# A change to a kernel

A Trainium2 kernel in Tile for eight cores. Each change is traced through the code before it is run; then its result is given, and at the end why.

## The inputs

From the reference program:

~~~python
D_MODEL = 1024
BATCH = 1
SEQ = 256
DEPTH = 4
CHUNK = 64
N_MIXERS = 3
N_RET = (DEPTH + 2) // 3
N_CONV = (DEPTH + 1) // 3
N_SB = DEPTH // 3
RET_HEADS = 4
RET_DK = D_MODEL // RET_HEADS
RET_DV = 2 * D_MODEL // RET_HEADS
ROPE_BASE = 10000.0
CONV_WIDTH = 31
SB_HEADS = 16
SB_DH = D_MODEL // SB_HEADS
SB_BLOCK = 128
D_FF = 4 * D_MODEL
EPS = 1e-6
kernel_name = "hybrid_ret_conv_stickbreak_trunk"
_drawn_inputs = setup_float32
def setup_float32(seed: int = 0) -> dict:
    key = jax.random.key(0)
    ks = iter(jax.random.split(key, 32))
    f32 = jnp.float32
    def nrm(shape, scale):
        return jax.random.normal(next(ks), shape, f32) * scale
    def gain(shape):
        return 1.0 + 0.02 * jax.random.normal(next(ks), shape, f32)
    D = D_MODEL
    return {
        "x": jax.random.normal(next(ks), (BATCH, SEQ, D), f32),
        "norm_mix": gain((DEPTH, D)),
        "norm_ffn": gain((DEPTH, D)),
        "ret_w_in": nrm((N_RET, D, 6 * D), D ** -0.5),
        "ret_q_norm": gain((N_RET, RET_DK)),
        "ret_k_norm": gain((N_RET, RET_DK)),
        "ret_gn_w": gain((N_RET, 2 * D)),
        "ret_gn_b": nrm((N_RET, 2 * D), 0.01),
        "ret_w_out": nrm((N_RET, 2 * D, D), (2 * D) ** -0.5),
        "conv_pw1_w": nrm((N_CONV, D, 2 * D), D ** -0.5),
        "conv_pw1_b": nrm((N_CONV, 2 * D), 0.01),
        "conv_dw_w": nrm((N_CONV, CONV_WIDTH, D), CONV_WIDTH ** -0.5),
        "conv_dw_b": nrm((N_CONV, D), 0.01),
        "conv_ln_w": gain((N_CONV, D)),
        "conv_ln_b": nrm((N_CONV, D), 0.01),
        "conv_pw2_w": nrm((N_CONV, D, D), D ** -0.5),
        "conv_pw2_b": nrm((N_CONV, D), 0.01),
        "sb_w_in": nrm((N_SB, D, 3 * D), D ** -0.5),
        "sb_q_norm": gain((N_SB, SB_DH)),
        "sb_k_norm": gain((N_SB, SB_DH)),
        "sb_w_out": nrm((N_SB, D, D), D ** -0.5),
        "ffn_w1": nrm((DEPTH, D, D_FF), D ** -0.5),
        "ffn_w2": nrm((DEPTH, D_FF, D), D_FF ** -0.5),
        "final_norm": gain((D,)),
    }
def setup_float32(seed=0):
    import zlib
    import numpy as np
    out = dict(_drawn_inputs(seed))
    spreads = {}
    factors = {'ret_q_norm': 3.941,
     'ret_k_norm': 3.81,
     'ret_gn_w': 3.886,
     'ret_gn_b': 7.832,
     'conv_pw1_b': 8.0,
     'conv_dw_b': 5.859,
     'conv_ln_w': 5.426,
     'conv_ln_b': 8.0,
     'conv_pw2_b': 7.444,
     'sb_q_norm': 28.374,
     'sb_k_norm': 27.884,
     'final_norm': 8.431}
    for name, (base, spread) in spreads.items():
        noise = np.random.default_rng([zlib.crc32(name.encode()), seed]).standard_normal(out[name].shape)
        drawn = base * np.exp(spread * noise) if base else spread * noise
        out[name] = __import__('jax').numpy.asarray(drawn.astype(out[name].dtype))
    for name, factor in factors.items():
        out[name] = (out[name] * factor).astype(out[name].dtype)
    return out
def setup_inputs():
    return {k: jnp.asarray(v).astype(jnp.bfloat16) for k, v in setup_float32(0).items()}
~~~

## The kernel

This version passes the check below. Parts that the changes do not touch are left out, as marked.

~~~python
import numpy as np
import ml_dtypes
from concourse import mybir
import concourse.bass as bass
AX = ("core_a", "core_b", "hbm")
AF = mybir.ActivationFunctionType
ALU = mybir.AluOpType
F32 = mybir.dt.float32
F16 = mybir.dt.float16
BF = mybir.dt.bfloat16
EPS = 1e-6
T = 128
ALLCORES = [list(range(8))]
# ... lines 14 to 29 left out
    }
def _consts():
    i128 = np.eye(128, dtype=np.float32)
    blk = np.zeros((128, 128), np.float32)
    blk[:64, :64] = 1.0
    blk[64:, 64:] = 1.0
    t = np.arange(128)
    neg = np.where(t[None, :] < t[:, None], 0.0, -1e9).astype(np.float32)
    cb = np.concatenate([i128, neg, blk], 1).astype(ml_dtypes.bfloat16)
    half = 128
    inv = 10000.0 ** (-np.arange(half, dtype=np.float64) / half)
# ... lines 41 to 66 stand in the diff
    with ExitStack() as es:
        wp = es.enter_context(tc.sbuf_pool(name="wp", bufs=1))
        cp = es.enter_context(tc.sbuf_pool(name="cp", bufs=1))
        xp = es.enter_context(tc.sbuf_pool(name="xp", bufs=1))
        tp = es.enter_context(tc.sbuf_pool(name="tp", bufs=2))
        pp = es.enter_context(tc.psum_pool(name="pp", bufs=1))
        def ps_mm(name):
            return pp.tile([128, 512], F32, name=name, tag="mm", bufs=5)
        def ps_sm(name):
            return pp.tile([128, 512], F32, name=name, tag="sm", bufs=3)
        def tmp(shape, dt, name, tag, bufs=2):
            return tp.tile(shape, dt, name=name, tag=tag, bufs=bufs)
        x_d = ins["x"]
        paced = []
        def dma(o, i, pace=0):
            d = nc.sync.dma_start(out=o, in_=i)
            if pace and len(paced) >= pace:
                tc.add_manual_dep(
                    d.ins,
                    paced[-pace].ins.name,
                    mybir.DependencyInfo(mybir.DependencyClass.Sync, mybir.DependencyReason.DATA),
                    reason="bound the loads in flight",
                )
            paced.append(d)
            return d
        def wload(shape, src, name, tag=None, bufs=1, pieces=1, pace=0):
            t = wp.tile(shape, BF, name=name, tag=tag or name, bufs=bufs)
            k = shape[1]
            for p in range(pieces):
                a, b = p * k // pieces, (p + 1) * k // pieces
                dma(t[:, a:b, :], src[:, a:b, :], pace)
            return t
        def kp(ap):
            return ap.rearrange("(k p) n -> p k n", p=128)
        W = {}
        def ld_ret(j, n, pace=0):
            wi = ins["ret_w_in"]
            if n == "o":
# ... lines 105 to 111 stand in the diff
            W["2", l] = wload([128, 4, 1024], kp(ins["ffn_w2"][l]), f"w2_{l}", "w2", bufs=2, pieces=4, pace=pace)
        xin = [cp.tile([128, 1024], BF, name=f"xin{s}") for s in range(2)]
        cb = cp.tile([128, 384], BF, name="cb")
        ch = cp.tile([128, 640], F16, name="ch")
# ... lines 116 to 136 stand in the diff
            (0, 4, ins["norm_mix"][:, bass.ds(pid * 128, 128)]),
            (4, 8, ins["norm_ffn"][:, :]),
            (8, 9, ins["final_norm"][:].rearrange("(a b) -> a b", a=1)),
            (9, 13, ins["ret_gn_w"][:, :].rearrange("j (a b) -> (j a) b", b=128)),
            (13, 17, ins["ret_gn_b"][:, :].rearrange("j (a b) -> (j a) b", b=128)),
            (17, 19, ins["ret_q_norm"][1].rearrange("(a b) -> a b", b=128)),
            (19, 21, ins["ret_k_norm"][1].rearrange("(a b) -> a b", b=128)),
        ]:
            dma(vec[a:b, :], src)
        ld_ret(0, "o")
        load_ffn(0, 3)
        rows = [
            (0, 31, ins["conv_dw_w"][0]),
            (31, 32, ins["conv_pw1_b"][:, bass.ds(pid * 128, 128)]),
            (32, 33, ins["conv_pw1_b"][:, bass.ds(pid * 128 + 1024, 128)]),
# ... lines 152 to 156 left out
        for a, b, src in rows:
            dma(vec2[a:b, :], src)
        for i, nm in enumerate(("sb_q_norm", "sb_k_norm")):
            for hh in range(2):
                dma(vec2[37 + i : 38 + i, hh * 64 : hh * 64 + 64], ins[nm][:, :])
        wi = ins["conv_pw1_w"]
        W["cg"] = wload([128, 8, 128], kp(wi[0, :, bass.ds(pid * 128 + 1024, 128)]), "wcg", pieces=2, pace=3)
        W["ca"] = wload([128, 8, 128], kp(wi[0, :, bass.ds(pid * 128, 128)]), "wca", pieces=2, pace=3)
        W["c2"] = wload([128, 8, 128], kp(ins["conv_pw2_w"][0]), "wc2", pieces=2, pace=3)
        load_ffn(1, 3)
        wi = ins["sb_w_in"]
        for i, nm in enumerate("qkv"):
            W["s" + nm] = wload([128, 8, 128], kp(wi[0, :, bass.ds(pid * 128 + 1024 * i, 128)]), "ws" + nm, pieces=2, pace=3)
        W["so"] = wload([128, 1, 1024], kp(ins["sb_w_out"][0]), "wso", pace=3)
# ... lines 171 to 173 left out
        load_ffn(3, 3)
        idb, neg, blk = cb[:, 0:128], cb[:, 128:256], cb[:, 256:384]
        idh = ch[:, 0:128]
        def const(shape, dt, val, name):
            t = cp.tile(shape, dt, name=name)
            G.memset(t[:], val)
            return t
        eps_t = const([128, 1], F32, EPS, "eps_t")
        one_t = const([128, 1], F32, 1.0, "one_t")
        o8 = const([8, 128], F32, 1.0 / 1024, "o8")
# ... lines 184 to 189 stand in the diff
        def act(o, i, f, bias=0.0, scale=1.0):
            return S.activation(o, i, f, bias=bias, scale=scale)
        def bc2(ap, n):
            return ap.unsqueeze(1).to_broadcast([ap.shape[0], n, ap.shape[1]])
        vaT = cp.tile([128, 12], F32, name="vaT")
        pv = pp.tile([128, 12], BF, name="pv_a", tag="sm", bufs=3)
        PE.transpose(pv[:], vec_a[:], cb[0:12, 0:12])
        V.tensor_copy(vaT[:], pv[:])
        vT = cp.tile([128, 21], F32, name="vT")
        vT2 = cp.tile([128, 39], F32, name="vT2")
        def load_cols(dst, src, n, name):
            pv2 = pp.tile([128, n], BF, name=name, tag="sm", bufs=3)
            PE.transpose(pv2[:], src[0:n, :], cb[0:n, 0:n])
            V.tensor_copy(dst[:], pv2[:])
        def col(i):
            return vT[:, i : i + 1]
        def col2(i):
            return vT2[:, i : i + 1]
        def rot_tables(j):
            gq = [vaT[:, 8:9], vaT[:, 9:10]] if j == 0 else [col(17), col(18)]
            gk = [vaT[:, 10:11], vaT[:, 11:12]] if j == 0 else [col(19), col(20)]
            C = cp.tile([128, 4, 256], F16, name=f"rc{j}", tag="rc", bufs=1)
            Sn = cp.tile([128, 4, 256], F16, name=f"rs{j}", tag="rs", bufs=1)
            e = V
            for i, g in enumerate(gk + gq):
                e.tensor_scalar(C[:, i, :], ch[:, 128:384], g, None, ALU.mult)
                e.tensor_scalar(Sn[:, i, :], ch[:, 384:640], g, None, ALU.mult)
            return C, Sn
        every, part_r, ev = {}, {}, {}
        for s in range(2):
# ... lines 220 to 233 stand in the diff
        cc = es.enter_context(tc.collective(replica_groups=ALLCORES, shared_outs=dests, sems=n_sems + 8))
        n_sent = [0]
        NL = 8
        pending = []
        def settle():
            slot, src = pending.pop(0)
            cc.wait_inc(cc.sems[n_sems + slot], G.remote_dma_broadcast_local_sem_inc, acquire_for_writing=[src[:]], block_collective=True)
        def bcast(dst, src, **kw):
            if len(pending) >= NL - 2:
                settle()
            i = n_sent[0]
            n_sent[0] += 1
            inc = cc.remote_dma_broadcast_einops(dst[:], src[:], remote_sem=cc.sems[i], local_sem=cc.sems[n_sems + i % NL], **kw)
            pending.append((i % NL, src))
            cc.wait_inc(cc.sems[i], inc, acquire=[dst[:]])
        def allgather(n, s, src):
            bcast(every[n, s], src, repeat="R p f -> S p R f")
            return every[n, s]
        def alltoall(n, s, src):
# ... lines 253 to 259 stand in the diff
        def rowbc(e, m, lhsT, name):
            p = ps_sm(name)
            PE.matmul(p[:, 0:m], lhsT, e[:], start=True, stop=True)
            return p
        def rsqrt(o, i, bias, scale, name):
            t = tmp(list(o.shape), F32, "ln_" + name, f"ln{o.shape[-1]}_{len(o.shape)}", 2)
            act(t[:], i, AF.Ln, bias=bias, scale=scale)
            act(o, t[:], AF.Exp, scale=-0.5)
        def sigmoid(x, shape, name):
            c = tmp(shape, F32, "sgc_" + name, f"sgc{len(shape)}", 2)
            act(c[:], x, AF.Exp, scale=-1.0)
            act(c[:], c[:], AF.Ln, bias=one_t[:])
            act(c[:], c[:], AF.Exp, scale=-1.0)
# ... lines 273 to 275 left out
        def set_pre(s, w, name, extra=None):
            xp_ = tmp([128, 128], F32, f"xpre_{name}{s}", f"xpre{s}", 2)
            if extra is None:
                G.tensor_scalar(xp_[:], X[s][:], w, None, ALU.mult)
            else:
                G.tensor_scalar(xp_[:], X[s][:], extra, w, ALU.add, ALU.mult)
            XP[s] = xp_
        def residual(s, ps_sum, w, name, bias=None):
            xw = tmp([128, 128], F16, f"xw_{name}{s}", f"xw{s}", 2)
            V.scalar_tensor_tensor(xw[:], ps_sum, w, XP[s][:], ALU.mult, ALU.add)
            e = allgather(name, s, xw)
            xn = tmp([128, 128], F32, f"x_{name}{s}", f"x{s}", 2)
            if bias is None:
                V.tensor_tensor(xn[:], ps_sum, X[s][:], ALU.add)
# ... lines 290 to 304 stand in the diff
            if want_b:
# ... lines 306 to 315 stand in the diff
        def mm_k(po, lhs, rhs):
            n = len(lhs)
            for i in range(n):
                PE.matmul(po, lhs[i], rhs[i], start=(i == 0), stop=(i == n - 1))
        def sum_parts(pr, name):
            p = ps_sm(name)
# ... lines 322 to 389 stand in the diff
                mm_k(psc[:, sc * 128 : (sc + 1) * 128], [kk[:, c, :] for c in range(2)], [kq[:, 2 + c, :] for c in range(2)])
            at = tmp([128, 2, 128], F16, f"at_{nm}", "at", 2)
# ... lines 392 to 440 stand in the diff
            set_pre(s, col(l + 1) if l < 3 else col(8), nm)
            tt = tmp([128, 4, 128], F16, f"tt_{nm}", "tt", 2)
            rb = None
            for h2 in range(2):
                p = ps_mm(f"pz_{nm}{h2}")
                for m in range(2):
                    mb = h2 * 2 + m
                    mm_k(p[:, m * 128 : (m + 1) * 128], [W["1", l][:, k, mb * 128 : (mb + 1) * 128] for k in range(8)], [e[:, k, :] for k in range(8)])
                if h2 == 0:
                    rb = norm_row(s, st, f"f{l}")[0]
# ... lines 451 to 487 stand in the diff
            V.tensor_tensor(msq[:], pm[:, 128:256], msq[:], ALU.subtract)
            V.tensor_scalar(msq[:], msq[:], 0.0, EPS, ALU.max, ALU.add)
            rs = tmp([128, 128], F32, f"rs_{nm}", "rsg", 2)
# ... lines 491 to 523 stand in the diff
            kn = tp.tile([128, 128], F16, name=f"kn_{nm}", tag=f"kn{s}", bufs=1)
# ... lines 525 to 539 stand in the diff
                for sc in range(s + 1):
                    d = slice(sc * 128, sc * 128 + 128)
                    PE.matmul(p[:, d], qn[hs, :], SBK[sc][hs, :], start=True, stop=(sc < s))
# ... lines 543 to 600 stand in the diff
            x0 = tmp([128, 128], F32, f"x0{s}", f"x{s}", 2)
            V.tensor_copy(x0[:], px[:])
            X[s] = x0
# ... lines 604 to 610 stand in the diff
                for c in range(4):
                    PE.transpose(pt[:, c, :], e[:, h2 * 4 + c, :], idh)
                pts.append(pt)
            pc = ps_sm(f"pfc{s}")
            PE.matmul(pc[:, 0:1], st[:], o8[:, 0:1], start=True, stop=True)
            rc = tmp([128, 1], F32, f"rcf{s}", "rcf", 2)
            rsqrt(rc[:], pc[:, 0:1], eps_t[:], 1.0, f"rcf{s}")
            for h2 in range(2):
                dst = ot[:, h2 * 512 : h2 * 512 + 512]
                srcv = pts[h2][:].rearrange("p a b -> p (a b)")
                if h2 == 0:
                    V.tensor_scalar(dst, srcv, rc[:], None, ALU.mult)
                else:
                    act(dst, srcv, AF.Copy, scale=rc[:])
            nc.sync.dma_start(out=out[0, s * 128 : (s + 1) * 128, :], in_=ot[:])
        shared = {}
        def once(key, make):
            if key not in shared:
                shared[key] = make()
            return shared[key]
        def make_diag():
            diag = cp.tile([128, 31, 128], BF, name="diag")
            for t in range(31):
                V.tensor_scalar(diag[:, t, :], idb, col2(t), None, ALU.mult)
            return diag
        def make_gq():
            gq = cp.tile([128, 1], F32, name="gq_sb")
# ... lines 638 to 650 stand in the diff
            once("cols2", lambda: load_cols(vT2, vec2, 39, "pv_c"))
            diag = once("diag", make_diag)
            yield from ffn(s, 0)
            yield from conv_layer(s, diag)
            yield from ffn(s, 1)
            yield from sb_layer(s, once("gq", make_gq))
            tabs = once("rot1", lambda: rot_tables(1))
            yield from ffn(s, 2)
            set_pre(s, col(7), f"r3{s}")
            e, st = HSTATE[s]
            yield from ret_layer(s, 3, 1, tabs, e, st)
# ... lines 662 to 677 stand in the diff
~~~

## The check

Each version is built for the chip and then run in the instruction-level simulator with its race detector on. The run must end, and the outputs must be finite and agree with the reference within bounds. A version can fail by a data race, a semaphore race, a deadlock, NaN or inf, wrong values, a read of memory that it has not written, or a refusal by the build. The simulator fills memory that was never written with NaN and refuses most reads of bytes that still belong to an earlier tile. Tile gives a tile its slot at its first write; tiles of one tag take their slots in the order in which the code first writes them, while other ready work may be reordered; a deadlock over slots is found when the kernel is built. The race detector takes semaphore waits and drains, with what follows from them, as order. Queue order serves between TensorE's matmuls and transposes, except in the row-tile case below; on another engine it does not order a compute instruction's write after an earlier compute instruction's read, whatever the distance. It also counts as data races, when nothing orders them, two engines on one PSUM bank and 32-partition quadrant, reads included; two matmuls from different row tiles of one tiling mode into one bank and quadrant; and two Pool instructions in which different Q7 cores both read or both write the same 16 partitions, the cores being counted from each operand's start partition. A wait on an engine's compute instruction covers its earlier compute instructions. Most reads of SBUF or PSUM bytes last written under another tensor's name are refused, padding included.

## Change 1, to the kernel above

~~~diff
--- before.py
+++ after.py
@@ -41,26 +41,23 @@
     ang = inv[:, None] * np.arange(256)[None, :]
     ch = np.concatenate([i128, np.cos(ang), np.sin(ang)], 1).astype(np.float16)
     dec = np.zeros((8, 128, 256), np.float32)
-    sel = np.zeros((64, 128), np.float32)
     idx = np.arange(256)
     for r in range(8):
         lg = np.log(1.0 - 2.0 ** (-5.0 - (r // 2)))
         D = np.exp(lg * np.abs(idx[:, None] - idx[None, :])) * ((idx[:, None] // 64) <= (idx[None, :] // 64)) / 16.0
         dec[r, :, 0:128] = D[0:128, 0:128]
         dec[r, :, 128:256] = D[0:128, 128:256]
-        p = r // 2 * 2
-        sel[r * 8 + p : r * 8 + p + 2, :] = 1.0 / 512
-    return cb, ch, dec.reshape(1024, 256), sel
+    return cb, ch, dec.reshape(1024, 256), i128
 def kernel(tc, ins, outs):
     nc = tc.nc
     out = outs[0]
     V, S, G, PE = nc.vector, nc.scalar, nc.gpsimd, nc.tensor
     S.preload_act_table_set("natural_log_exp_and_others")
-    cb_np, ch_np, dec_np, sel_np = _consts()
+    cb_np, ch_np, dec_np, idf_np = _consts()
     cb_d = nc.inline_tensor(cb_np, "c_bf")
     ch_d = nc.inline_tensor(ch_np, "c_fh")
     dec_d = nc.inline_tensor(dec_np, "c_dec")
-    sel_d = nc.inline_tensor(sel_np, "c_sel")
+    idf_d = nc.inline_tensor(idf_np, "c_idf")
     pid = nc.partition_id()
     head = pid // 2
     from contextlib import ExitStack
@@ -105,7 +102,14 @@
                 src = kp(ins["ret_w_out"][j])
                 W["o", j] = wload([128, 2, 1024], src, f"wo{j}", "wo", pieces=2, pace=pace)
                 return
-            off = {"q": head * 256, "k": head * 256 + 1024, "v": pid * 256 + 2048, "g": pid * 256 + 4096}[n]
+            if n == "v":
+                t = wp.tile([128, 8, 512], BF, name=f"wv{j}", tag="wv", bufs=1)
+                for h, off in enumerate((pid * 256 + 2048, head * 1024 + 2304 - pid * 256)):
+                    for a in (0, 4):
+                        dma(t[:, a : a + 4, h * 256 : h * 256 + 256], kp(wi[j, :, bass.ds(off, 256)])[:, a : a + 4, :], pace)
+                W["v", j] = t
+                return
+            off = {"q": head * 256, "k": head * 256 + 1024, "g": pid * 256 + 4096}[n]
             W[n, j] = wload([128, 8, 256], kp(wi[j, :, bass.ds(off, 256)]), f"w{n}{j}", f"w{n}", pieces=2, pace=pace)
         def load_ffn(l, pace):
             W["1", l] = wload([128, 8, 512], kp(ins["ffn_w1"][l]), f"w1_{l}", "w1", bufs=3, pieces=4, pace=pace)
@@ -116,21 +120,21 @@
         vec_a = cp.tile([12, 128], BF, name="vec_a")
         xs_in = cp.tile([128, 2, 128], BF, name="xs_in")
         dec = cp.tile([128, 256], F32, name="dec")
-        sel = cp.tile([8, 128], F32, name="sel")
+        idf = cp.tile([128, 128], F32, name="idf")
         vec = cp.tile([24, 128], BF, name="vec")
         vec2 = cp.tile([40, 128], BF, name="vec2")
         dma(xin[0][:], x_d[0, 0:128, :])
+        dma(cb[:], cb_d[:, :])
         dma(vec_a[0:8, :], ins["norm_mix"][0].rearrange("(a b) -> a b", b=128))
         dma(vec_a[8:10, :], ins["ret_q_norm"][0].rearrange("(a b) -> a b", b=128))
         dma(vec_a[10:12, :], ins["ret_k_norm"][0].rearrange("(a b) -> a b", b=128))
+        dma(idf[:], idf_d[:, :])
         dma(ch[:], ch_d[:, :])
         dma(xin[1][:], x_d[0, 128:256, :])
-        dma(cb[:], cb_d[:, :])
         ld_ret(0, "k")
         ld_ret(0, "q")
         ld_ret(0, "v")
         dma(dec[:], dec_d[bass.ds(pid * 128, 128), :])
-        dma(sel[:], sel_d[bass.ds(pid * 8, 8), :])
         dma(xs_in[:], x_d[0, :, bass.ds(pid * 128, 128)].rearrange("(s p) c -> p s c", p=128))
         ld_ret(0, "g")
         for a, b, src in [
@@ -184,6 +188,8 @@
         onec = const([128, 1], BF, 1.0, "onec")
         onech = const([128, 1], F16, 1.0, "onech")
         c256 = const([128, 128], BF, 1.0 / 256, "c256")
+        c512 = const([128, 128], BF, 1.0 / 512, "c512")
+        k1024 = const([128, 128], F32, 1.0 / 1024, "k1024")
         ones_scan = const([128, 256], F32, 1.0, "ones_scan")
         hb = cp.tile([128, 30 + 256], F16, name="hb")
         G.memset(hb[:, 0:30], 0.0)
@@ -220,14 +226,12 @@
             eb_ = [xp.tile([128, 8, 128], F16, name=f"ev_{g}{s}") for g in range(2)]
             pb_ = [xp.tile([128, 8, 128], F16, name=f"pr_{g}{s}") for g in range(2)]
             sb_ = [xp.tile([8, 128], F32, name=f"st_{g}{s}") for g in range(2)]
-            gb_ = xp.tile([8, 256], F32, name=f"stg_{s}")
             for i, n in enumerate(["f0", "m1", "f1", "m2", "f2", "m3", "f3", "fin"]):
                 every[n, s] = eb_[i % 2]
                 ev["x" + n, s] = sb_[i % 2]
             every["c2", s] = xp.tile([128, 8, 128], F16, name=f"ev_c2{s}")
             for i, n in enumerate(["m0", "f0", "f1", "m2", "f2", "m3", "f3"]):
                 part_r[n, s] = pb_[i % 2]
-            ev["g0", s] = ev["g3", s] = gb_
             ev["ln", s] = xp.tile([8, 256], F32, name=f"stl_{s}")
         n_sems = sum(len(d) for d in (every, part_r, ev))
         dests = [t[:] for t in {id(t): t for d in (every, part_r, ev) for t in d.values()}.values()]
@@ -253,7 +257,7 @@
             bcast(part_r[n, s], src, rearrange="R p S f -> S p R f")
             return part_r[n, s]
         def rowgather(n, s, ps_row, m):
-            st = tmp([1, m], F32, f"row_{n}{s}", f"row{m}", 3)
+            st = tmp([1, m], F32, f"row_{n}{s}", f"row{m}", 3 if m == 128 else 2)
             act(st[:], ps_row, AF.Copy)
             bcast(ev[n, s], st, repeat="R p f -> S (R p) f")
             return ev[n, s]
@@ -290,15 +294,24 @@
             else:
                 V.scalar_tensor_tensor(xn[:], ps_sum, bias, X[s][:], ALU.add, ALU.add)
             X[s] = xn
-            yield
+            yield 0.5, 0.9
             sq = tmp([128, 128], BF, f"sq_{name}{s}", f"sq{s}", 2)
             act(sq[:], xn[:], AF.Square)
             pr = ps_sm(f"psq_{name}{s}")
             PE.matmul(pr[0:1, 0:128], onec[:], sq[:], start=True, stop=True)
             st = rowgather("x" + name, s, pr[0:1, 0:128], 128)
             HSTATE[s] = (e, st)
+            yield 0.1, 1.1
         def norm_row(s, st, name, want_b=False, want_c=False):
-            p = rowbc(st, 128, o8[:], f"pms_{name}{s}")
+            p = ps_sm(f"pms_{name}{s}")
+            if isinstance(st, tuple):
+                PE.matmul(p[:, 0:128], k1024[:], st[1][:], start=True, stop=True)
+                c, c_scale = st[0][:], 1.0 / 1024
+            else:
+                PE.matmul(p[:, 0:128], o8[:], st[:], start=True, stop=True)
+                if want_c:
+                    PE.matmul(p[:, 128:129], st[:], o8[:, 0:1], start=True, stop=True)
+                c, c_scale = p[:, 128:129], 1.0
             rb = tmp([128, 128], F32, f"rb_{name}{s}", f"rb{s}", 2)
             rsqrt(rb[:], p[:, 0:128], eps_t[:], 1.0, f"rb{name}{s}")
             eb = rc = vs = None
@@ -306,10 +319,8 @@
                 eb = tmp([128, 128], F32, f"eb_{name}{s}", f"eb{s}", 2)
                 V.tensor_scalar(eb[:], p[:, 0:128], EPS, EPS, ALU.add, ALU.mult)
             if want_c:
-                pc = ps_sm(f"pmc_{name}{s}")
-                PE.matmul(pc[:, 0:1], st[:], o8[:, 0:1], start=True, stop=True)
                 vs = tmp([128, 1], F32, f"vs_{name}{s}", f"vs{s}", 2)
-                V.tensor_scalar(vs[:], pc[:, 0:1], EPS, None, ALU.add)
+                V.tensor_scalar(vs[:], c, c_scale, EPS, ALU.mult, ALU.add)
                 rc = tmp([128, 1], F32, f"rc_{name}{s}", f"rcc{s}", 2)
                 rsqrt(rc[:], vs[:], 0.0, 1.0, f"rc{name}{s}")
             return rb, eb, rc, vs
@@ -322,68 +333,70 @@
             for r in range(8):
                 PE.matmul(p[:, 0:128], idh, pr[:, r, :], start=(r == 0), stop=(r == 7))
             return p[:, 0:128]
-        def out_proj(s, w, src_chunks, name):
+        def out_proj(s, w, src_chunks, name, rows=None):
+            rows = rows or list(range(len(src_chunks)))
             part = tmp([128, 8, 128], F16, f"part_{name}{s}", f"part{s}", 2)
             for hb_ in range(2):
                 p = ps_mm(f"po_{name}{s}{hb_}")
                 for m in range(4):
                     mb = hb_ * 4 + m
-                    mm_k(p[:, m * 128 : (m + 1) * 128], [w[:, c, mb * 128 : (mb + 1) * 128] for c in range(len(src_chunks))], src_chunks)
+                    mm_k(p[:, m * 128 : (m + 1) * 128], [w[:, c, mb * 128 : (mb + 1) * 128] for c in rows], src_chunks)
                 dst = part[:, hb_ * 4 : hb_ * 4 + 4, :].rearrange("p a b -> p (a b)")
                 if hb_ == 0:
                     act(dst, p[:], AF.Copy)
-                    yield
+                    yield 0.27 * len(rows), 0
                 else:
                     act(dst[:, 0:256], p[:, 0:256], AF.Copy)
                     V.tensor_copy(dst[:, 256:512], p[:, 256:512])
             PR[s] = alltoall(name, s, part)
-            yield
+            yield 0.27 * len(rows), 2.3
         PR = [None, None]
         K2, VV, SKR, HSTATE = {}, {}, {}, {}
         def ret_layer(s, l, j, tabs, e, st):
             C, Sn = tabs
             nm = f"r{l}{s}"
-            if st is not None:
-                rb, eb, rc, vs = norm_row(s, st, f"m{l}", True, True)
-            pk = ps_mm(f"pkq_{nm}")
+            sl = slice(s * 128, (s + 1) * 128)
+            kq = tp.tile([128, 4, 128], F16, name=f"kq_{nm}", tag=f"kq{s}", bufs=1)
+            K2[l, s] = kq
+            sq = tmp([128, 4, 128], BF, f"rsq_{nm}", "rsq", 2)
             for i, wn in enumerate(("k", "q")):
+                pk = ps_mm(f"p{wn}_{nm}")
                 for c in range(2):
-                    mm_k(pk[:, (i * 2 + c) * 128 : (i * 2 + c + 1) * 128], [W[wn, j][:, k, c * 128 : (c + 1) * 128] for k in range(8)], [e[:, k, :] for k in range(8)])
-            sq = tmp([128, 4, 128], BF, f"rsq_{nm}", "rsq", 2)
-            act(sq[:].rearrange("p a b -> p (a b)"), pk[:], AF.Square)
-            pk4 = pk[:].rearrange("p (a b) -> p a b", a=4)
-            t1 = tmp([128, 4, 128], F32, f"t1_{nm}", "big2k", 5)
-            t2 = tmp([128, 4, 128], F32, f"t2_{nm}", "big2k", 5)
-            V.tensor_tensor(t1[:], pk4, C[:, :, s * 128 : (s + 1) * 128], ALU.mult)
-            V.tensor_tensor(t2[:], pk4, Sn[:, :, s * 128 : (s + 1) * 128], ALU.mult)
-            kq = tp.tile([128, 4, 128], F16, name=f"kq_{nm}", tag=f"kq{s}", bufs=1)
-            V.tensor_tensor(kq[:, 0::2, :], t1[:, 0::2, :], t2[:, 1::2, :], ALU.subtract)
-            V.tensor_tensor(kq[:, 1::2, :], t2[:, 0::2, :], t1[:, 1::2, :], ALU.add)
-            K2[l, s] = kq
-            yield
+                    mm_k(pk[:, c * 128 : (c + 1) * 128], [W[wn, j][:, k, c * 128 : (c + 1) * 128] for k in range(8)], [e[:, k, :] for k in range(8)])
+                i2 = slice(2 * i, 2 * i + 2)
+                pk2 = pk[:, 0:256].rearrange("p (a b) -> p a b", a=2)
+                t1 = tmp([128, 2, 128], F32, f"t1_{nm}{wn}", "rot1", 2)
+                t2 = tmp([128, 2, 128], F32, f"t2_{nm}{wn}", "rot2", 2)
+                V.tensor_tensor(t1[:], pk2, C[:, i2, sl], ALU.mult)
+                V.tensor_tensor(t2[:], pk2, Sn[:, i2, sl], ALU.mult)
+                V.tensor_tensor(kq[:, 2 * i, :], t1[:, 0, :], t2[:, 1, :], ALU.subtract)
+                V.tensor_tensor(kq[:, 2 * i + 1, :], t2[:, 0, :], t1[:, 1, :], ALU.add)
+                act(sq[:, i2, :], pk2, AF.Square)
+                yield 1.05, 0
             pvv = ps_mm(f"pv_{nm}")
-            mm_k(pvv[:, 0:256], [e[:, k, :] for k in range(8)], [W["v", j][:, k, :] for k in range(8)])
-            v = tp.tile([128, 256], F16, name=f"v_{nm}", tag=f"v{s}", bufs=1)
-            act(v[:], pvv[:, 0:256], AF.Copy)
+            mm_k(pvv[:], [e[:, k, :] for k in range(8)], [W["v", j][:, k, :] for k in range(8)])
+            v0 = tmp([128, 512], F16, f"v0_{nm}", "v0", 1)
+            vsum = tmp([128, 1], F32, f"vsum_{nm}", "vsum", 2)
+            S.activation(v0[:], pvv[:], AF.Copy, accum_out=vsum[:])
+            vm = tmp([128, 1], F32, f"vm_{nm}", "vm", 2)
+            V.tensor_scalar(vm[:], vsum[:], 1.0 / 512, None, ALU.mult)
+            v = tp.tile([128, 512], F16, name=f"v_{nm}", tag=f"v{s}", bufs=1)
+            V.tensor_scalar(v[:], v0[:], vm[:], None, ALU.subtract)
             VV[l, s] = v
+            rb, eb, rc, vs = norm_row(s, st, f"m{l}", True, True)
             psk = ps_sm(f"psk_{nm}")
             mm_k(psk[:, 0:1], [sq[:, c, :] for c in range(2)], [c256[:, 0:1]] * 2)
-            pq = ps_sm(f"pq_{nm}")
-            mm_k(pq[:, 0:128], [c256[:]] * 2, [sq[:, 2 + c, :] for c in range(2)])
+            mm_k(psk[:, 128:256], [c256[:]] * 2, [sq[:, 2 + c, :] for c in range(2)])
             skr = tp.tile([128, 1], F32, name=f"skr_{nm}", tag=f"skr{s}", bufs=1)
             epsb = tmp([128, 128], F32, f"epsb_{nm}", f"epsb{s}", 1)
-            if st is None:
-                rsqrt(skr[:], psk[:, 0:1], eps_t[:], 1.0, f"sk{nm}")
-                V.tensor_scalar(epsb[:], pq[:, 0:128], EPS, EPS, ALU.add, ALU.mult)
-            else:
-                u = tmp([128, 1], F32, f"sku_{nm}", "sku", 2)
-                V.scalar_tensor_tensor(u[:], vs[:], EPS, psk[:, 0:1], ALU.mult, ALU.add)
-                V.tensor_tensor(u[:], u[:], vs[:], ALU.mult)
-                rsqrt(skr[:], u[:], 0.0, 1.0, f"sk{nm}")
-                V.tensor_tensor(epsb[:], pq[:, 0:128], eb[:], ALU.add)
-                V.tensor_scalar(epsb[:], epsb[:], EPS, None, ALU.mult)
+            u = tmp([128, 1], F32, f"sku_{nm}", "sku", 2)
+            V.scalar_tensor_tensor(u[:], vs[:], EPS, psk[:, 0:1], ALU.mult, ALU.add)
+            V.tensor_tensor(u[:], u[:], vs[:], ALU.mult)
+            rsqrt(skr[:], u[:], 0.0, 1.0, f"sk{nm}")
+            V.tensor_tensor(epsb[:], psk[:, 128:256], eb[:], ALU.add)
+            V.tensor_scalar(epsb[:], epsb[:], EPS, None, ALU.mult)
             SKR[l, s] = skr
-            yield
+            yield 2.4, 0
             psc = ps_mm(f"psc_{nm}")
             for sc in range(s + 1):
                 kk = K2[l, sc]
@@ -392,49 +405,38 @@
             for sc in range(s + 1):
                 d = dec[:, 0:128] if sc == s else dec[:, 128:256]
                 V.scalar_tensor_tensor(at[:, sc, :], psc[:, sc * 128 : (sc + 1) * 128], SKR[l, sc][:], d, ALU.mult, ALU.mult)
-            yield
+            yield 0.25, 0
             pg = ps_mm(f"pg_{nm}")
             for c in range(2):
                 mm_k(pg[:, c * 128 : (c + 1) * 128], [W["g", j][:, k, c * 128 : (c + 1) * 128] for k in range(8)], [e[:, k, :] for k in range(8)])
-            yield
+            yield 1.05, 0
             py = ps_mm(f"py_{nm}")
-            for c in range(2):
+            for c in range(4):
                 mm_k(py[:, c * 128 : (c + 1) * 128], [VV[l, sc][:, c * 128 : (c + 1) * 128] for sc in range(s + 1)], [at[:, sc, :] for sc in range(s + 1)])
-            ysb = tmp([128, 2, 128], F16, f"ysb_{nm}", "ysb", 2)
-            ysq = tmp([128, 2, 128], BF, f"ysq_{nm}", "ysq", 2)
-            V.tensor_copy(ysb[:].rearrange("p a b -> p (a b)"), py[:, 0:256])
-            act(ysq[:].rearrange("p a b -> p (a b)"), py[:, 0:256], AF.Square)
-            pst = ps_sm(f"pst_{nm}")
-            mm_k(pst[0:1, 0:128], [onech[:]] * 2, [ysb[:, c, :] for c in range(2)])
-            mm_k(pst[0:1, 128:256], [onec[:]] * 2, [ysq[:, c, :] for c in range(2)])
-            est = rowgather(f"g{l}", s, pst[0:1, 0:256], 256)
+            ysq = tmp([128, 4, 128], BF, f"ysq_{nm}", "ysq", 2)
+            act(ysq[:].rearrange("p a b -> p (a b)"), py[:], AF.Square)
             gs = tmp([128, 2, 128], F32, f"gs_{nm}", "gs", 2)
-            pg2 = pg[:, 0:256].rearrange("p (a b) -> p a b", a=2)
-            if st is None:
-                V.tensor_scalar(gs[:], pg2, -80.0, None, ALU.max)
-            else:
-                V.tensor_tensor(gs[:], pg2, bc2(rb[:], 2), ALU.mult)
-                V.tensor_scalar(gs[:], gs[:], -80.0, None, ALU.max)
+            V.tensor_tensor(gs[:], pg[:, 0:256].rearrange("p (a b) -> p a b", a=2), bc2(rb[:], 2), ALU.mult)
+            V.tensor_scalar(gs[:], gs[:], -80.0, None, ALU.max)
             sg = sigmoid(gs[:], [128, 2, 128], nm)
             V.tensor_tensor(sg[:], sg[:], gs[:], ALU.mult)
-            yield
-            pm = rowbc(est, 256, sel[:], f"pgn_{nm}")
-            msq = tmp([128, 128], F32, f"msq_{nm}", "msq", 2)
-            act(msq[:], pm[:, 0:128], AF.Square)
-            V.tensor_tensor(msq[:], pm[:, 128:256], msq[:], ALU.subtract)
-            V.scalar_tensor_tensor(msq[:], msq[:], 0.0, epsb[:], ALU.max, ALU.add)
+            ya = tmp([128, 2, 128], F32, f"ya_{nm}", "ya", 2)
+            sgb = tmp([128, 2, 128], F16, f"sgb_{nm}", "sgb", 2)
+            for c in range(2):
+                V.scalar_tensor_tensor(ya[:, c, :], py[:, c * 128 : (c + 1) * 128], col(9 + 2 * j + c), sg[:, c, :], ALU.mult, ALU.mult)
+                act(sgb[:, c, :], sg[:, c, :], AF.Copy, scale=col(13 + 2 * j + c))
+            pst = ps_sm(f"pst_{nm}")
+            PE.matmul(pst[:, 0:128], idf[:], epsb[:], start=True, stop=False)
+            yield 0.5, 0.5
+            for c in range(4):
+                PE.matmul(pst[:, 0:128], c512[:], ysq[:, c, :], start=False, stop=(c == 3))
             rs = tmp([128, 128], F32, f"rs_{nm}", "rsg", 2)
-            rsqrt(rs[:], msq[:], 0.0, 1.0, f"gn{nm}")
-            yn = tmp([128, 2, 128], F32, f"yn_{nm}", "yn", 2)
-            V.tensor_tensor(yn[:], ysb[:], bc2(pm[:, 0:128], 2), ALU.subtract)
-            V.tensor_tensor(yn[:], yn[:], bc2(rs[:], 2), ALU.mult)
-            for c in range(2):
-                act(yn[:, c, :], yn[:, c, :], AF.Identity, scale=col(9 + 2 * j + c), bias=col(13 + 2 * j + c))
+            rsqrt(rs[:], pst[:, 0:128], 0.0, 1.0, f"gn{nm}")
             yg = tmp([128, 2, 128], F16, f"yg_{nm}", "yg", 2)
-            V.tensor_tensor(yg[:], yn[:], sg[:], ALU.mult)
-            yield from out_proj(s, W["o", j], [yg[:, c, :] for c in range(2)], f"m{l}")
+            V.tensor_tensor(yg[:], ya[:], bc2(rs[:], 2), ALU.mult)
+            yield 0.3, 1.4
+            yield from out_proj(s, W["o", j], [sgb[:, c, :] for c in range(2)] + [yg[:, c, :] for c in range(2)], f"m{l}", [0, 1, 0, 1])
             yield from residual(s, sum_parts(PR[s], f"psum_{nm}"), col(4 + l), f"f{l}")
-            yield
         def ffn(s, l):
             e, st = HSTATE[s]
             nm = f"f{l}{s}"
@@ -451,37 +453,37 @@
                 u = tmp([128, 2, 128], F32, f"u_{nm}{h2}", "u", 2)
                 V.scalar_tensor_tensor(u[:], p[:, 0:256].rearrange("p (a b) -> p a b", a=2), 0.0, bc2(rb[:], 2), ALU.max, ALU.mult)
                 act(tt[:, h2 * 2 : h2 * 2 + 2, :], u[:], AF.Square)
-            yield
+            yield 2.3, 0.7
             yield from out_proj(s, W["2", l], [tt[:, c, :] for c in range(4)], f"f{l}")
             nxt, w = (f"m{l + 1}", col(l + 1)) if l < 3 else ("fin", col(8))
             yield from residual(s, sum_parts(PR[s], f"psum_{nm}"), w, nxt)
-            yield
         def conv_layer(s, diag):
             e, st = HSTATE[s]
             nm = f"c{s}"
-            rb = norm_row(s, st, "m1")[0]
             set_pre(s, col(5), nm, extra=col2(36))
             pa = ps_mm(f"pag_{nm}")
             for i, wn in enumerate(("cg", "ca")):
                 mm_k(pa[:, i * 128 : (i + 1) * 128], [W[wn][:, k, :] for k in range(8)], [e[:, k, :] for k in range(8)])
+            rb = norm_row(s, st, "m1")[0]
             ag = tmp([128, 2, 128], F32, f"ag_{nm}", "agc", 2)
             V.tensor_tensor(ag[:], pa[:, 0:256].rearrange("p (a b) -> p a b", a=2), bc2(rb[:], 2), ALU.mult)
             gt = tmp([128, 128], F32, f"gt_{nm}", "gtc", 2)
             V.tensor_scalar(gt[:], ag[:, 0, :], col2(32), -80.0, ALU.add, ALU.max)
             sg = sigmoid(gt[:], [128, 128], nm)
             V.scalar_tensor_tensor(hb[:, 30 + s * 128 : 158 + s * 128], ag[:, 1, :], col2(31), sg[:], ALU.add, ALU.mult)
-            yield
+            yield 1.3, 2.2
             po = ps_mm(f"pcv_{nm}")
             mm_k(po[:, 0:128], [diag[:, t, :] for t in range(31)], [hb[:, s * 128 + t : s * 128 + t + 128] for t in range(31)])
             o16 = tmp([128, 128], F16, f"o16_{nm}", "o16", 2)
             osq = tmp([128, 128], BF, f"osq_{nm}", "osq", 2)
             V.tensor_scalar(o16[:], po[:, 0:128], col2(33), None, ALU.add)
             act(osq[:], po[:, 0:128], AF.Square, bias=col2(33))
+            yield 2.0, 0.5
             pst = ps_sm(f"pst_{nm}")
             PE.matmul(pst[0:1, 0:128], onech[:], o16[:], start=True, stop=True)
             PE.matmul(pst[0:1, 128:256], onec[:], osq[:], start=True, stop=True)
             est = rowgather("ln", s, pst[0:1, 0:256], 256)
-            yield
+            yield 0.1, 1.4
             pm = rowbc(est, 256, o8[:], f"pln_{nm}")
             msq = tmp([128, 128], F32, f"msq_{nm}", "msq", 2)
             act(msq[:], pm[:, 0:128], AF.Square)
@@ -491,33 +493,37 @@
             rsqrt(rs[:], msq[:], 0.0, 1.0, f"ln{nm}")
             yn = tmp([128, 128], F32, f"yn_{nm}", "ync", 2)
             V.tensor_tensor(yn[:], o16[:], pm[:, 0:128], ALU.subtract)
+            V.tensor_scalar(yn[:], yn[:], col2(34), None, ALU.mult)
             V.tensor_tensor(yn[:], yn[:], rs[:], ALU.mult)
-            V.tensor_scalar(yn[:], yn[:], col2(34), col2(35), ALU.mult, ALU.add)
-            V.tensor_scalar(yn[:], yn[:], -80.0, None, ALU.max)
+            V.tensor_scalar(yn[:], yn[:], col2(35), -80.0, ALU.add, ALU.max)
             sg = sigmoid(yn[:], [128, 128], nm + "b")
             h2 = tmp([128, 128], F16, f"h2_{nm}", "h2", 2)
             V.tensor_tensor(h2[:], sg[:], yn[:], ALU.mult)
             e2 = allgather("c2", s, h2)
-            yield
+            yield 0.4, 4.8
             p = ps_sm(f"pw2_{nm}")
             mm_k(p[:, 0:128], [W["c2"][:, k, :] for k in range(8)], [e2[:, k, :] for k in range(8)])
             yield from residual(s, p[:, 0:128], col(5), "f1", bias=col2(36))
-            yield
         SBK, SBV = {}, {}
         def sb_layer(s, gq):
             e, st = HSTATE[s]
             nm = f"s{s}"
-            rb, eb, rc, vs = norm_row(s, st, "m2", True, True)
             set_pre(s, col(6), nm)
             pqk = ps_mm(f"pqk_{nm}")
             for i, wn in enumerate(("sq", "sk")):
                 mm_k(pqk[:, i * 128 : (i + 1) * 128], [W[wn][:, k, :] for k in range(8)], [e[:, k, :] for k in range(8)])
+            rb, eb, rc, vs = norm_row(s, st, "m2", True, True)
             sq = tmp([128, 256], BF, f"ssq_{nm}", "ssq", 2)
             act(sq[:], pqk[:, 0:256], AF.Square)
-            yield
+            yield 1.3, 0
+            pvv = ps_sm(f"psv_{nm}")
+            mm_k(pvv[:, 0:128], [e[:, k, :] for k in range(8)], [W["sv"][:, k, :] for k in range(8)])
+            v = tp.tile([128, 128], F16, name=f"sv_{nm}", tag=f"sv{s}", bufs=1)
+            V.tensor_scalar(v[:], pvv[:, 0:128], rc[:], None, ALU.mult)
+            SBV[s] = v
             pss = ps_sm(f"pss_{nm}")
             PE.matmul(pss[:, 0:256], blk, sq[:], start=True, stop=True)
-            fac = tmp([128, 2, 128], F32, f"fac_{nm}", "fac", 2)
+            fac = tmp([128, 2, 128], F32, f"fac_{nm}", "fac", 1)
             V.scalar_tensor_tensor(fac[:], pss[:, 0:256].rearrange("p (a b) -> p a b", a=2), 1.0 / 64, bc2(eb[:], 2), ALU.mult, ALU.add)
             rsqrt(fac[:], fac[:], 0.0, 1.0, f"fa{nm}")
             qn = tmp([128, 128], F16, f"qn_{nm}", "qn", 2)
@@ -525,15 +531,13 @@
             V.scalar_tensor_tensor(qn[:], pqk[:, 0:128], gq[:], fac[:, 0, :], ALU.mult, ALU.mult)
             V.scalar_tensor_tensor(kn[:], pqk[:, 128:256], col2(38), fac[:, 1, :], ALU.mult, ALU.mult)
             SBK[s] = kn
-            yield
-            pvv = ps_sm(f"psv_{nm}")
-            mm_k(pvv[:, 0:128], [e[:, k, :] for k in range(8)], [W["sv"][:, k, :] for k in range(8)])
-            v = tp.tile([128, 128], F16, name=f"sv_{nm}", tag=f"sv{s}", bufs=1)
-            V.tensor_scalar(v[:], pvv[:, 0:128], rc[:], None, ALU.mult)
-            SBV[s] = v
-            yield
+            yield 0.7, 1.7
             n = (s + 1) * 128
-            pz, ab = [], tmp([128, 2, 256], F32, f"ab_{nm}", "big2k", 5)
+            pz = []
+            ab = tmp([128, 2, 256], F32, f"ab_{nm}", "big2k", 4)
+            sp = tmp([128, 2, 256], F32, f"sp_{nm}", "big2k", 4)
+            cs = tmp([128, 2, 256], F32, f"cs_{nm}", "big2k", 4)
+            aw = tmp([128, 2, 256], F16, f"aw_{nm}", "sbaw", 2)
             for h in range(2):
                 p = ps_mm(f"pz_{nm}{h}")
                 hs = slice(h * 64, h * 64 + 64)
@@ -543,58 +547,49 @@
                     if sc == s:
                         PE.matmul(p[:, d], idb, neg, start=False, stop=True)
                 pz.append(p)
-                act(ab[:, h, 0:n], p[:, 0:n], AF.Abs)
-            act(ab[:, :, 0:n], ab[:, :, 0:n], AF.Exp, scale=-1.0)
-            act(ab[:, :, 0:n], ab[:, :, 0:n], AF.Ln, bias=one_t[:])
-            sp = tmp([128, 2, 256], F32, f"sp_{nm}", "big2k", 5)
-            cs = tmp([128, 2, 256], F32, f"cs_{nm}", "big2k", 5)
-            aw = tmp([128, 2, 256], F16, f"aw_{nm}", "sbaw", 2)
             for h in range(2):
+                act(ab[:, h, 0:n], pz[h][:, 0:n], AF.Abs)
+                act(ab[:, h, 0:n], ab[:, h, 0:n], AF.Exp, scale=-1.0)
+                act(ab[:, h, 0:n], ab[:, h, 0:n], AF.Ln, bias=one_t[:])
                 V.scalar_tensor_tensor(sp[:, h, 0:n], pz[h][:, 0:n], 0.0, ab[:, h, 0:n], ALU.max, ALU.add)
                 V.tensor_tensor_scan(cs[:, h, 0:n][:, ::-1], ones_scan[:, 0:n], sp[:, h, 0:n][:, ::-1], 0.0, ALU.mult, ALU.add)
                 V.tensor_tensor(cs[:, h, 0:n], pz[h][:, 0:n], cs[:, h, 0:n], ALU.subtract)
-            act(aw[:, :, 0:n], cs[:, :, 0:n], AF.Exp)
-            yield
+                act(aw[:, h, 0:n], cs[:, h, 0:n], AF.Exp)
+            yield 0.3, 3.5
             pt = pp.tile([128, 4, 128], F16, name=f"pt_{nm}", tag="sm", bufs=3)
+            awt = tmp([128, 4, 128], F16, f"awt_{nm}", "awt", 2)
             for h in range(2):
                 for sc in range(s + 1):
                     PE.transpose(pt[:, h * 2 + sc, :], aw[:, h, sc * 128 : sc * 128 + 128], idh)
-            awt = tmp([128, 4, 128], F16, f"awt_{nm}", "awt", 2)
-            if s == 0:
-                V.tensor_copy(awt[:, 0::2, :], pt[:, 0::2, :])
-            else:
-                V.tensor_copy(awt[:], pt[:])
-            yield
+                V.tensor_copy(awt[:, h * 2 : h * 2 + s + 1, :], pt[:, h * 2 : h * 2 + s + 1, :])
+            yield 0.2, 0.6
             y = tmp([128, 128], F16, f"sy_{nm}", "sy", 2)
+            py = ps_sm(f"spy_{nm}")
             for h in range(2):
-                py = ps_sm(f"spy_{nm}{h}")
                 hs = slice(h * 64, h * 64 + 64)
                 mm_k(py[hs, 0:128], [SBV[sc][:, hs] for sc in range(s + 1)], [awt[:, h * 2 + sc, :] for sc in range(s + 1)])
-                act(y[hs, :], py[hs, 0:128], AF.Copy)
-            yield
+            act(y[:], py[:, 0:128], AF.Copy)
+            yield 0.2, 0.4
             yield from out_proj(s, W["so"], [y[:]], "m2")
             yield from residual(s, sum_parts(PR[s], f"psum_{nm}"), col(6), "f2")
-            yield
         def embed(s):
             ss = tmp([128, 1], F32, f"ss{s}", "ss", 2)
-            junk = tmp([128, 1024], BF, f"junk{s}", "b2k", 3)
-            S.activation(junk[:], xin[s][:], AF.Square, accum_out=ss[:])
-            r = tmp([128, 1], F32, f"r0{s}", "r0", 2)
-            rsqrt(r[:], ss[:], eps_t[:], 1.0 / 1024, f"r0{s}")
-            hx = tmp([128, 1024], F16, f"hx{s}", "b2k", 3)
-            V.tensor_scalar(hx[:], xin[s][:], r[:], None, ALU.mult)
-            e = cp.tile([128, 8, 128], F16, name=f"e0{s}")
+            junk = tmp([128, 1024], BF, f"junk{s}", "b2k", 2)
+            e = every["c2", s]
             for h2 in range(2):
-                pt = pp.tile([128, 4, 128], F16, name=f"pt0{s}{h2}", tag="mm", bufs=5)
+                pt = pp.tile([128, 4, 128], BF, name=f"pt0{s}{h2}", tag="mm", bufs=5)
                 for c in range(4):
-                    PE.transpose(pt[:, c, :], hx[:, (h2 * 4 + c) * 128 : (h2 * 4 + c + 1) * 128], idh)
+                    PE.transpose(pt[:, c, :], xin[s][:, (h2 * 4 + c) * 128 : (h2 * 4 + c + 1) * 128], idb)
                 for c in range(4):
                     cc_ = h2 * 4 + c
-                    if h2 == 0:
+                    if c % 2 == 0:
                         V.tensor_scalar(e[:, cc_, :], pt[:, c, :], vaT[:, cc_ : cc_ + 1], None, ALU.mult)
                     else:
                         act(e[:, cc_, :], pt[:, c, :], AF.Copy, scale=vaT[:, cc_ : cc_ + 1])
-            return e
+            S.activation(junk[:], xin[s][:], AF.Square, accum_out=ss[:])
+            dss = tmp([128, 128], F32, f"dss{s}", "dss", 2)
+            V.tensor_scalar(dss[:], idf[:], ss[:], None, ALU.mult)
+            return e, (ss, dss)
         def embed_x(s):
             px = pp.tile([128, 128], BF, name=f"px{s}", tag="sm", bufs=3)
             PE.transpose(px[:], xs_in[:, s, :], idb)
@@ -604,7 +599,7 @@
             set_pre(s, col(4), f"e{s}")
         def final(s):
             e, st = HSTATE[s]
-            ot = tmp([128, 1024], BF, f"ot{s}", "b2k", 3)
+            ot = tmp([128, 1024], BF, f"ot{s}", "b2k", 2)
             pts = []
             for h2 in range(2):
                 pt = pp.tile([128, 4, 128], F16, name=f"ptf{s}{h2}", tag="mm", bufs=5)
@@ -638,13 +633,12 @@
             V.tensor_scalar(gq[:], col2(37), 0.125, None, ALU.mult)
             return gq
         def network(s):
-            e = embed(s)
+            e, st = embed(s)
             tabs = once("rot0", lambda: rot_tables(0))
-            yield
-            ret0 = ret_layer(s, 0, 0, tabs, e, None)
-            for i in range(4):
-                next(ret0)
-                yield
+            yield 0.5, 1.0
+            ret0 = ret_layer(s, 0, 0, tabs, e, st)
+            for i in range(5):
+                yield next(ret0)
             once("cols", lambda: load_cols(vT, vec, 21, "pv_b"))
             embed_x(s)
             yield from ret0
@@ -662,16 +656,18 @@
             yield from ffn(s, 3)
             final(s)
         with tc.manual_schedule(engines={mybir.EngineType.PE}):
-            gens = [network(0), network(1)]
-            live = [True, True]
-            turn = 0
-            while any(live):
-                for s in range(2):
-                    if live[s] and (s == 0 or turn >= 2 or not live[0]):
-                        try:
-                            next(gens[s])
-                        except StopIteration:
-                            live[s] = False
-                turn += 1
+            gens = {0: network(0), 1: network(1)}
+            ready = {0: 0.0, 1: 3.0}
+            clock = 0.0
+            while gens:
+                s = min(gens, key=lambda i: (max(ready[i], clock), i))
+                clock = max(clock, ready[s])
+                try:
+                    dur, lat = next(gens[s])
+                except StopIteration:
+                    del gens[s]
+                    continue
+                clock += dur
+                ready[s] = clock + lat
         while pending:
             settle()
~~~

### Trace

1. The hunks, in order.
 - Constants: `sel` goes, `i128` is returned as fp32 and loaded as `idf`.
 - `ld_ret` "v": tile [128,8,512], four DMAs.
 - Load order: `cb` and `idf` earlier, `sel` gone.
 - New memsets `c512`, `k1024`.
 - `gb_` and `ev["g0"/"g3"]` removed; `n_sems` shrinks; row256 `bufs` 3 to 2.
 - `residual` and all generators yield pairs.
 - `norm_row`: tuple branch; column statistic moves to `p[:, 128:129]`.
 - `out_proj` gains `rows`.
 - `ret_layer` rewritten: v centred over 512, no statistics gather, `pst` accumulates `epsb` and squares.
 - conv and sb regrouped: `fac` bufs 1, big2k 4, `py` one bank.
 - `embed` writes `every["c2", s]`; b2k 2.
 - Driver: a clock in place of turns.

2. Does the second v offset name the other half of the head? It is `head * 1024 + 2304 - pid * 256`. For pid 0: 2304, own 2048. For pid 1: 2048, own 2304. For pid 5 (head 2): 2048+2304-1280 = 3072, own 3328. For pid 7: 3072+2304-1792 = 3584, own 3840. Even with head and pid ranged independently, the offset stays within 512 to 5376, and 5376+256 is below 6144. The DMAs cover k 0-3 and 4-7 by columns 0-255 and 256-511, so all 512 columns are written; chunks 0 and 1 are the core's own half.

3. Is the new norm equal to the old? `vm` is `vsum`/512 per token, and subtracting it from v centres y over all 512 columns, because y is linear in v. `pst` is `idf.T @ epsb`, which is `epsb`, plus four `c512` products, which give the mean square. With raw q, `epsb` is EPS*(mean q² + EPS*vs), the scaled eps. The output (y*rs*gw + gb)*sg is split into `yg` and `sgb`, each multiplied by w chunks 0,1 through `rows=[0,1,0,1]`. Values agree.

4. Does the tuple path of `norm_row` agree? `k1024.T @ dss` sums a diagonal, giving ss[q]/1024 in every partition; `vs` is ss/1024 + EPS. `embed` leaves e unnormalised, as the later layer does, and `skr`, `rb` and `epsb` carry the scale. `dss` and `idf` are written before PE reads them, under those names.

5. Does a second start in one bank spoil the first? In `norm_row` both groups are single closed matmuls in disjoint columns; the Trainium skill's PSUM page says `first_mm` clears bits, not data. `psk[:, 0:1]` is closed before `psk[:, 128:256]` starts. The open group in `pst` spans a yield, but its bank belongs to that tile, so the other stream's starts land elsewhere.

6. sb `py`: h=0 writes partitions 0-63, h=1 writes 64-127 of one bank. Contraction is 128 rows in both, so the row tile is the same and only the column tile differs. The zero region is per quadrant, so h=1 leaves quadrants 0 and 1. In `pt`, V copies h=0 between PE's transposes; Tile orders two engines on one bank within a tensor. For s=0 slots 0 and 2 are written, and exactly those are copied and read.

7. Operands. The v matmul has N=512, one bank. `accum_out` is fp32. Each V instruction takes one PSUM tensor at most: `ya` reads `py` with `sg` in SBUF, `u` reads `psk` with `vs` in SBUF. Pool gains only SBUF memsets. BF transposes write BF tiles. No printed use of `sel` remains.

8. Can a remote c2 write land in `every["c2", s]` while PE still reads e? All reads of e (k, q, v, g) precede `out_proj` in PE order; this core's m0 part is sent after those. Another core's c2 send follows its `sum_parts` over all eight m0 parts, each awaited with `cc.wait_inc`. So the late write is ordered behind this core's reads by semaphores, and behind the V and ACT writes that PE awaited. The same chain separates f0 and f1 in `eb_[0]`. The moved `norm_row` calls still read `st` before the layer's next send.

9. Semaphore counts. Per s: 9 `every`, 7 `part_r`, 9 `ev`, so 25, and 50 in all. Sends per s: eight xw, c2, seven alltoalls, eight rows and ln, 25. Each `cc.sems[i]` is used once. Local slot i is settled at send i+6, before reuse at i+8.

10. Can stream 1 reach `K2[l, 0]` before stream 0 makes it? Both run the same list of (dur, lat). When both stand at step p, stream 0 finished it at an earlier clock, so its ready time is no later, and a tie picks 0. Start: ready 0 and 3. First trips: s0 embed to 0.5, ready 1.5; s0 again, through k, q, v, psc, pg to 7.3, py to 7.8, ready 8.3; then s1 embed fits. Middle trip: the conv latency of 4.8 lets s1 catch up, never pass. Last: s0 stops first and is deleted. Every generator's printed yield is now a pair, and `yield next(ret0)` five times stops after pg, so `cols` is loaded before `col(9 + ...)`.

11. Could that lag deadlock slots? w2 holds two layers, w1 three; the trips leave s1 about a layer behind, so ffn 2 of s0 does not need a slot that s1's ffn 0 has yet to use. mm tiles held over a yield are `pg` or `pqk`, one per stream, of five. In sm, `pst` of one stream plus p and psk of the other make three, and p's readers need no later PE work. ab, sp, cs die inside their slice; `ya`, `sgb`, `at`, `ysq` live one per stream with two buffers; `v0` and `fac` are consumed at once; row256 has only two uses. No cycle shows.

12. Space per partition: +4096 (wv), +4096 (rot), +1024 (v), +1024 (v0), +1024 (dss), +1024 (sgb) and under 1 KiB of constants stand against -4096 (e0), -2048 (big2k), -2048 (b2k), -2048 (stg), -1024 (fac), -1024 (row256); ya replaces yn and the wider ysq replaces ysb. Growth is below 1 KiB.

13. No step leads to a fault. The riskiest new access is the local write and read of `every["c2", s]`, a remote destination; it is closed by the m0 `cc.wait_inc` that precedes any c2 send. The clock driver is next and keeps stream 0 first. The forecast is that the check is passed.

Verdict before the run: it passes the check (chance of passing: 80 in 100).

### Result

The version deadlocked.

~~~text
concourse.bass_interp.DeadlockException: Deadlock detected!
Tile v_r00_393 (needed by I-394, InstTensorScalarPtr from kernel.py::384) is waiting for a slot of tag 'v0' of pool 'tp' (bufs=1); all of that tag's slots are held by v0_r00_388.
Tile rc1_1722 (needed by I-1724, InstTensorScalarPtr from kernel.py::221) is waiting for a slot of tag 'rc' of pool 'cp' (bufs=1); all of that tag's slots are held by rc0_319.
Tile rs1_1723 (needed by I-1725, InstTensorScalarPtr from kernel.py::222) is waiting for a slot of tag 'rs' of pool 'cp' (bufs=1); all of that tag's slots are held by rs0_320.
Tile w2_2_217 (needed by I-218, InstDMACopy from kernel.py::79) is waiting for a slot of tag 'w2' of pool 'wp' (bufs=2); all of that tag's slots are held by w2_0_166, w2_1_196.
If the tiles on a line above must be live at the same time, raise bufs= for their tag or give some of them another tag.
Core 0, ins I-221, InstDMACopy from kernel.py::79 deadlocked waiting for instruction I-218, InstDMACopy from kernel.py::79 to complete in instruction I-221
Core 0, ins I-223, InstDMACopy from kernel.py::79 deadlocked waiting for instruction I-219, InstDMACopy from kernel.py::79 to complete in instruction I-223
Core 0, ins I-229, InstDMACopy from kernel.py::79 deadlocked waiting for instruction I-227, InstDMACopy from kernels/tile_own_55
~~~

## Trying a fix

The first line of the message says that `v_r00_393` wants a slot of tag 'v0' in pool 'tp', `bufs=1`, held by `v0_r00_388`. Change 1 gives the uncentred copy the literal tag "v0" through `tmp`, which draws from `tp`. The centred tile takes `tag=f"v{s}"` from the same pool, which for s=0 is also "v0". I-394, `V.tensor_scalar(v[:], v0[:], vm[:], ...)`, writes the second tile while reading the first, so the slot it waits for is freed only after it has run. The rc, rs and w2 lines and the DMA waits follow from the stalled stream; the message is cut at its end. A repair needs separate tags. Renaming the new temporary keeps the tags of the long-lived `v{s}` tiles. More buffers would leave the accidental sharing in place. No other printed new tag meets a formatted one in `tp`.

~~~diff
--- before.py
+++ after.py
@@ -376,5 +376,5 @@
             pvv = ps_mm(f"pv_{nm}")
             mm_k(pvv[:], [e[:, k, :] for k in range(8)], [W["v", j][:, k, :] for k in range(8)])
-            v0 = tmp([128, 512], F16, f"v0_{nm}", "v0", 1)
+            v0 = tmp([128, 512], F16, f"v0_{nm}", "vraw", 1)
             vsum = tmp([128, 1], F32, f"vsum_{nm}", "vsum", 2)
             S.activation(v0[:], pvv[:], AF.Copy, accum_out=vsum[:])
~~~

The uncentred copy now has its own slot, freed once the centring has read it, and `v0` and `v1` each belong to one stream's values. The pool grows by 1024 bytes per partition over the failing version, which the trace's space sum already counted. The remaining risk is a fault that the deadlock hid: a wait over `w2` or a PSUM slot under the new interleaving, or a race on `every["c2", s]`. A recount finds neither, so a pass is likely. Chance of passing: 80 in 100.

The patched version passed the check.

The pass confirms that separate tags remove the deadlock, and that with change 1 otherwise intact the build finds no further slot cycle and the simulator reports no race or wrong value; the patched version was not run on a chip. The patch cures the fault for the check, adds no order and gives up no part of the change, only the 1024 bytes per partition of the new slot. The printed code shows no other place to mend. The run does not show by itself that the rc, rs and w2 lines were consequences, though none of them returned. The try's sentence that a repair needs separate tags is too strong: by the printed code, two buffers for the shared tag would also give `v` a slot beside the raw tile (not run).

## Why change 1 failed

The rule is Tile's: tiles of one tag in one pool share its slots, and a tile gets its slot at its first write. The earlier kernel also used tag `v{s}`, but `act(v[:], pvv[:, 0:256], AF.Copy)` wrote v straight from PSUM. The tag's only tiles were the v tiles of layers 0 and 3, and neither is read by the instruction that first writes the other.

On a chip. The build stops while the instructions are being ordered, so no program exists and nothing reaches a chip.

The trace in hindsight. Step 11 went wrong: "`v0` and `fac` are consumed at once". It assumed that `v0` had a slot to itself and never formatted `f"v{s}"` for s = 0. Being consumed at once does not help when the consumer is also the first writer of the next tile on that slot.

Step 12 made the same assumption: it adds 1024 bytes for `v0` on top of v, while the failing version sizes one shared slot of 1024 bytes. The sum fits the patched version, and its conclusion of small growth stands.

A further cycle was also missed (not run): were the first passed with one slot, stream 1's raw tile would need the slot that stream 0's v holds until stream 1's `py`, which itself needs the v made from that raw tile. The new tag removes this too. With these two cycles, "No cycle shows" in step 11 and "No step leads to a fault" in step 13 are false as well.

The offsets in step 2, the 25 sends per stream in step 9 and the clock values in step 10 recount correctly.

To carry over. When a change adds a tile to a pool, expand every f-string tag of that pool, new or old, for each index value and look for a match between tags meant to be separate; with bufs=1, an instruction that reads the old tile and first writes the new one can never start.
